# A change to a kernel

A Trainium2 kernel in Tile. Each change is traced through the code before it is run; then its result is given, and at the end why.

## The inputs

From the reference program:

~~~python
D_MODEL = 1024
BATCH = 1
SEQ = 2048
DEPTH = 1
CHUNK = 64
D_MIX = 2 * D_MODEL
SSD_WIDTH = D_MIX // 2
SSD_HEAD_DIM = 64
SSD_HEADS = SSD_WIDTH // SSD_HEAD_DIM
SSD_GROUPS = 2
SSD_STATE = 128
SSD_CONV = 4
SSD_XBC = SSD_WIDTH + 2 * SSD_GROUPS * SSD_STATE
ML_WIDTH = D_MIX - SSD_WIDTH
ML_HEADS = 8
ML_HEAD_DIM = ML_WIDTH // ML_HEADS
ML_CONV = 4
IN_COLS = (SSD_WIDTH + SSD_XBC + SSD_HEADS) + (4 * ML_WIDTH + 2 * ML_HEADS)
MOE_GROUPS = 4
EXPERTS_PER_GROUP = 8
N_EXPERTS = MOE_GROUPS * EXPERTS_PER_GROUP
TOP_K = 2
D_EXPERT = D_MODEL // 2
EPS = 1e-6
STAB_INIT = -1e30
kernel_name = "hybrid_ssd_mlstm_hiermoe_block"
_drawn_inputs = setup_inputs
def setup_inputs(seed: int = 0) -> dict:
    key = jax.random.key(seed)
    ks = jax.random.split(key, 26)
    nrm = lambda k, s, sc: jax.random.normal(k, s, jnp.float32) * sc
    dt0 = jnp.exp(jax.random.uniform(ks[6], (DEPTH, SSD_HEADS), jnp.float32, math.log(1e-3), math.log(1e-1)))
    return {
        "x": jax.random.normal(ks[0], (BATCH, SEQ, D_MODEL), jnp.float32),
        "norm1_w": 1.0 + nrm(ks[1], (DEPTH, D_MODEL), 0.02),
        "w_in": nrm(ks[2], (DEPTH, D_MODEL, IN_COLS), D_MODEL ** -0.5),
        "ssd_conv_w": nrm(ks[3], (DEPTH, SSD_CONV, SSD_XBC), SSD_CONV ** -0.5),
        "ssd_conv_b": nrm(ks[4], (DEPTH, SSD_XBC), 0.02),
        "ssd_dt_bias": dt0 + jnp.log(-jnp.expm1(-dt0)),
        "ssd_a_log": jnp.log(jax.random.uniform(ks[5], (DEPTH, SSD_HEADS), jnp.float32, 1.0, 16.0)),
        "ssd_d": 1.0 + nrm(ks[7], (DEPTH, SSD_HEADS), 0.1),
        "ssd_norm_w": 1.0 + nrm(ks[8], (DEPTH, SSD_WIDTH), 0.02),
        "ml_conv_w": nrm(ks[9], (DEPTH, ML_CONV, 2 * ML_WIDTH), ML_CONV ** -0.5),
        "ml_conv_b": nrm(ks[10], (DEPTH, 2 * ML_WIDTH), 0.02),
        "ml_i_bias": nrm(ks[11], (DEPTH, ML_HEADS), 0.1),
        "ml_f_bias": 3.0 + 3.0 * jax.random.uniform(ks[12], (DEPTH, ML_HEADS), jnp.float32),
        "ml_norm_w": 1.0 + nrm(ks[13], (DEPTH, ML_WIDTH), 0.02),
        "w_out": nrm(ks[14], (DEPTH, D_MIX, D_MODEL), D_MIX ** -0.5),
        "norm2_w": 1.0 + nrm(ks[15], (DEPTH, D_MODEL), 0.02),
        "router_g_w": nrm(ks[16], (DEPTH, D_MODEL, MOE_GROUPS), D_MODEL ** -0.5),
        "router_g_b": nrm(ks[17], (DEPTH, MOE_GROUPS), 0.01),
        "router_e_w": nrm(ks[18], (DEPTH, D_MODEL, N_EXPERTS), D_MODEL ** -0.5),
        "router_e_b": nrm(ks[19], (DEPTH, N_EXPERTS), 0.01),
        "exp_w_gate": nrm(ks[20], (DEPTH, N_EXPERTS, D_MODEL, D_EXPERT), D_MODEL ** -0.5),
        "exp_w_up": nrm(ks[21], (DEPTH, N_EXPERTS, D_MODEL, D_EXPERT), D_MODEL ** -0.5),
        "exp_w_down": nrm(ks[22], (DEPTH, N_EXPERTS, D_EXPERT, D_MODEL), D_EXPERT ** -0.5),
        "norm_f_w": 1.0 + nrm(ks[23], (D_MODEL,), 0.02),
    }
def setup_inputs(seed=0):
    import zlib
    import numpy as np
    out = dict(_drawn_inputs(seed))
    spreads = {}
    factors = {'ssd_norm_w': 10.332,
     'ml_conv_b': 4.011,
     'ml_i_bias': 64.0,
     'ml_norm_w': 16.059,
     'router_g_b': 28.155,
     'router_e_b': 19.045,
     'norm_f_w': 8.469,
     'norm2_w': 4.923}
    for name, (base, spread) in spreads.items():
        noise = np.random.default_rng([zlib.crc32(name.encode()), seed]).standard_normal(out[name].shape)
        drawn = base * np.exp(spread * noise) if base else spread * noise
        out[name] = __import__('jax').numpy.asarray(drawn.astype(out[name].dtype))
    for name, factor in factors.items():
        out[name] = (out[name] * factor).astype(out[name].dtype)
    return out
~~~

## The kernel

This version passes the check below. Parts that the changes do not touch are left out, as marked.

~~~python
from contextlib import ExitStack
from itertools import chain, islice
import concourse.bass as bass
import concourse.tile as tile
from concourse import mybir
from concourse._compat import with_exitstack
F32 = mybir.dt.float32
F32R = mybir.dt.float32r
I32 = mybir.dt.int32
U32 = mybir.dt.uint32
AF = mybir.ActivationFunctionType
OP = mybir.AluOpType
PSUM = bass.MemoryType.PSUM
DRAM = bass.MemoryType.DRAM
D = 1024
S = 2048
T = 512
NB = S // T
L = 128
NC = T // L
KD = D // 128
SH = 16
MH = 8
NE = 32
ASIDE = (4, 5, 6, 7, 24, 25, 26, 27)
NG = 4
NL = NE + NG
GE = NE // NG
FE = 512
EPS = 1e-6
NEG = -1e30
Z0, X0, B0, DT0, Q0, K0, V0, O0, I0 = 0, 1024, 2048, 2560, 2576, 3600, 4624, 5648, 6672
# ... lines 33 to 41 stand in the diff
def bc(ap, shape):
    return ap.to_broadcast(shape)
@with_exitstack
def hybrid_block_kernel(ctx, tc, x, norm1_w, w_in, ssd_conv_w, ssd_conv_b, ssd_dt_bias, ssd_a_log,
                        ssd_d, ssd_norm_w, ml_conv_w, ml_conv_b, ml_i_bias, ml_f_bias, ml_norm_w,
                        w_out, norm2_w, router_g_w, router_g_b, router_e_w, router_e_b,
                        exp_w_gate, exp_w_up, exp_w_down, norm_f_w, out, nblk=NB, dbg=None):
    nc = tc.nc
    V, A, G, PE = nc.vector, nc.scalar, nc.gpsimd, nc.tensor
    dbg = dbg or {}
    consts = ctx.enter_context(tc.tile_pool(name="consts", bufs=1))
    dram = ctx.enter_context(tc.tile_pool(name="dram", bufs=1, space=DRAM))
    x1d = dram.tile([S, D], F32, name="x1d")
    accd = dram.tile([S, D], F32, name="accd")
    rx, mx = ExitStack(), ExitStack()
    rt = rx.enter_context(tc.tile_pool(name="rt", bufs=1, side="right"))
    ps_s = ctx.enter_context(tc.tile_pool(name="ps_s", bufs=2, space=PSUM))
    ps_y = ctx.enter_context(tc.tile_pool(name="ps_y", bufs=2, space=PSUM))
    pers = mx.enter_context(tc.tile_pool(name="pers", bufs=1))
    hp = mx.enter_context(tc.tile_pool(name="hp", bufs=2))
    ring = mx.enter_context(tc.tile_pool(name="ring", bufs=6))
    blk = mx.enter_context(tc.tile_pool(name="blk", bufs=1))
    gcol = mx.enter_context(tc.tile_pool(name="gcol", bufs=2))
    wp = mx.enter_context(tc.tile_pool(name="wp", bufs=2))
    tmp = mx.enter_context(tc.tile_pool(name="tmp", bufs=2))
    ps_acc = mx.enter_context(tc.tile_pool(name="ps_acc", bufs=4, space=PSUM))
    def sc(shape, name):
        return ps_s.tile(shape, F32, name=name, tag="sc")
    def x_load(b):
        xt = []
        for i in range(4):
            if i % 2 == 0:
                xi = ring.tile([128, 2, D], F32, name="xi", tag="ring")
            nc.sync.dma_start(xi[:, i % 2, :], x[b * T + i * 128:b * T + i * 128 + 128, :])
            xt.append(xi[:, i % 2, :])
        return xt
    x0 = x_load(0)
    it = tmp.tile([128, 128], I32, name="it", tag="ta")
    G.iota(it, pattern=[[1, 128]], base=0, channel_multiplier=-1)
    ident = consts.tile([128, 128], F32, name="ident")
    V.tensor_scalar(ident, it, 0.0, None, op0=OP.is_equal)
    tri = pers.tile([128, 128], F32, name="tri")
    V.tensor_scalar(tri, it, 0.0, None, op0=OP.is_ge)
    neg = pers.tile([128, 128], F32, name="neg")
    V.tensor_scalar(neg, tri, 1.0, -NEG, op0=OP.subtract, op1=OP.mult)
    ones = consts.tile([128, 128], F32, name="ones")
    V.memset(ones, 1.0)
    selA = pers.tile([128, 24], F32R, name="selA")
    V.tensor_tensor(selA[:, 0:16], ident[:, 0:16], ident[:, 32:48], op=OP.add)
    V.tensor_tensor(selA[:, 16:24], ident[:, 64:72], ident[:, 96:104], op=OP.add)
    selB = pers.tile([128, 8], F32R, name="selB")
    V.tensor_tensor(selB, ident[:, 0:8], ident[:, 32:40], op=OP.add)
    tris = consts.tile([128, 128], F32, name="tris")
    V.tensor_scalar(tris, it, 0.0, None, op0=OP.is_gt)
    eio = consts.tile([128, NE], F32, name="eio")
    G.iota(eio, pattern=[[1, NE]], base=0, channel_multiplier=0, allow_small_or_imprecise_dtypes=True)
    gio = consts.tile([128, NE], F32, name="gio")
    G.iota(gio, pattern=[[1, NG], [0, NE // NG]], base=0, channel_multiplier=0,
           allow_small_or_imprecise_dtypes=True)
    tio = consts.tile([128, S // 128], F32, name="tio")
    G.iota(tio, pattern=[[128, S // 128]], base=0, channel_multiplier=1, allow_small_or_imprecise_dtypes=True)
    lst = dram.tile([NL * S, 8], I32, name="lst")
    ohs = consts.tile([128, NL], F32, name="ohs")
    V.memset(ohs, 0.0)
    eti = consts.tile([128, 2, NE], I32, name="eti")
    etf = consts.tile([128, 2, 3, NE], F32, name="etf")
    enz = consts.tile([128, 4, 3, 8], I32, name="enz")
    slz = consts.tile([128, 4, 3], I32, name="slz")
    cnt = consts.tile([1, 2 * NL + 2], I32, name="cnt")
    pcol = consts.tile([128, 172], F32, name="pcol")
    gb = pers.tile([128, 32], F32, name="gb")
    coef = pers.tile([128, 24], F32, name="coef")
    dco = pers.tile([128, SH], F32, name="dco")
    wg = pers.tile([128, KD, 64], F32R, name="wg")
    selg = pers.tile([64, 32], F32, name="selg")
    V.tensor_tensor(selg, ident[0:64, 0:32], ident[0:64, 32:64], op=OP.add)
    wr = consts.tile([128, KD, 36], F32, name="wr")
    rb = consts.tile([128, 36], F32, name="rb")
    CW_S, CW_M, CB_S, CB_M, N1, NS, NM, N2 = 0, 48, 112, 124, 140, 148, 156, 164
    if True:
        rows = tmp.tile([128, 2, 128], F32, name="rows", tag="th", bufs=3)
        V.memset(rows, 0.0)
        def prow(at, src, n):
            r, j = at % 124, at // 124
            G.dma_start(rows[r:r + n, j, :], src)
# ... lines 127 to 150 left out
        wgr = tmp.tile([128, KD, 32], F32, name="wgr", tag="cacc")
# ... lines 152 to 154 left out
        for k in range(KD):
# ... lines 156 to 163 left out
        for k in range(KD):
            V.tensor_scalar(wr[:, k, :], wr[:, k, :], pcol[:, N2 + k:N2 + k + 1], None, op0=OP.mult)
    def rsqrt_steps(pool, o, v, n, pool_engine=False):
# ... lines 167 to 171 left out
        for i in range(3):
            if pool_engine:
                G.tensor_tensor(t, r, r, op=OP.mult)
                G.tensor_tensor(t, t, v, op=OP.mult)
                G.tensor_scalar(t, t, -0.5, 1.5, op0=OP.mult, op1=OP.add)
                G.tensor_tensor(o, t, r, op=OP.mult)
# ... lines 178 to 190 left out
    G.memset(hist, 0.0)
    st = pers.tile([128, 2, T], F32, name="st")
    G.memset(st, 0.0)
    cst = pers.tile([128, MH, 129], F32, name="cst")
    G.memset(cst, 0.0)
# ... lines 196 to 211 left out
    def wpieces(w, r0, nk, c0, scale=None):
        for kp in range(nk // 2):
            raw = wp.tile([128, 2, T], F32, name="raw", tag="raw")
            a = r0 + kp * 256
            loads.append(nc.sync.dma_start(raw, w[a:a + 256, c0:c0 + T].rearrange("(k p) c -> p k c", p=128)))
# ... lines 217 to 224 left out
    def product(kind, w, r0, nk, c0, src, scale=None, side=iter(())):
        acc = accs()
        ps = wpieces(w, r0, nk, c0, scale)
        for k0 in range(0, nk, 2):
            two = [next(ps), next(ps)]
            for i in range(4):
                s = slice(i * 128, i * 128 + 128)
                for k, whi, wlo in two:
# ... lines 233 to 243 left out
    def conv(ps, ct, dest):
# ... lines 245 to 247 left out
        G.tensor_copy(raw[:, 0:3], hist[:, ct, :])
        A.copy(raw[:, 3:], ps)
        h = G.tensor_copy(hist[:, ct, :], raw[:, T:T + 3])
# ... lines 251 to 257 left out
        if aside:
            A.activation(t, raw[:, 0:T], AF.Identity, scale=w[0])
            G.tensor_tensor(a, a, t, op=OP.add)
# ... lines 261 to 273 left out
    def h_prep(xt, hs):
# ... lines 275 to 277 left out
        two = [[hp.tile([128, 4, T], F32R, name=n, tag=n) for n in ("hh", "hl")] for q in range(2)]
        hs += [[t[:, k % 4, :] for t in two[k // 4]] for k in range(KD)]
# ... lines 280 to 284 left out
        V.tensor_scalar(sst, sst, 1.0 / D, EPS, op0=OP.mult, op1=OP.add)
        rsqrt(gcol, rst, sst, 4)
        for i in range(4):
# ... lines 288 to 291 left out
            for q in range(2):
# ... lines 293 to 296 left out
                hh, hl = (a[:, :, i * 128:i * 128 + 128] for a in two[q])
                split(hh, hl, tp)
                yield
    def gates1(hs, to):
        gp = ps_y.tile([64, T], F32, name="gp", tag="py")
        for k in range(KD):
            for n in range(2):
                PE.matmul(gp, wg[:, k, :], hs[k][n], start=k + n == 0, stop=k + n == KD)
# ... lines 305 to 319 left out
        A.activation(sy, sy, AF.Exp, scale=-1.0)
# ... lines 321 to 419 left out
    def route(b, r, alloc=None):
# ... lines 421 to 425 left out
        V.tensor_scalar(sq, sq, 1.0 / D, EPS, op0=OP.mult, op1=OP.add)
# ... lines 427 to 491 left out
        if alloc:
# ... lines 493 to 496 left out
            for t in range(2):
# ... lines 498 to 500 left out
                V.tensor_tensor(eti[:, t], etf[:, t, 0], pe[:, t, 0], op=OP.add)
# ... lines 502 to 508 left out
        G.memset(en, 0)
# ... lines 510 to 531 left out
    def enlist(en, sl, i, n):
        d = G.indirect_dma_start(out=lst, out_offset=bass.IndirectOffsetOnAxis(ap=sl[:, i, n:n + 1], axis=0),
# ... lines 534 to 537 left out
        scat.append(d)
# ... lines 539 to 543 left out
    def scaled(x1, alloc):
        for n in range(2):
            n2 = alloc([128, T], F32, name="n2", tag="cacc")
            nc.sync.dma_start(n2, norm2_w[:, n * T:n * T + T].to_broadcast([128, T]))
            for i in range(4):
                xh = x1[:, i, n * T:n * T + T]
                G.tensor_tensor(xh, xh, n2, op=OP.mult)
                yield
    def routed(b, x1, rs):
        yield from route_half(1, x1, rs, tmp.tile)
        _, en, sl = route(b, rs)
        todo.extend((en, sl, i, n) for i in range(4) for n in range(3))
# ... lines 556 to 560 left out
    def moe(x1, x1s, rs):
        me = ExitStack()
        wr_ = me.enter_context(tc.tile_pool(name="m_raw", bufs=RAW, reuse_waits="tile"))
        wk = me.enter_context(tc.tile_pool(name="m_w", bufs=WK, reuse_waits="tile"))
        pa = me.enter_context(tc.tile_pool(name="m_pa", bufs=4, space=PSUM, reuse_waits="tile"))
        seq = list(range(NE))
        lows = []
        def piece(raw):
# ... lines 569 to 572 left out
            if len(lows) < FIRST:
                lows.append(low)
# ... lines 575 to 577 left out
        def load(w, e, r, c):
            raw = wr_.tile([128, 2, T], F32, name="mraw", tag="mraw")
            w = w[e] if isinstance(e, int) else w[bass.ds(e, 1)].rearrange("o r c -> (o r) c")
            loads.append(nc.sync.dma_start(raw, w[r:r + 256, c:c + T].rearrange("(k p) c -> p k c", p=128)))
            return raw
        def up_loads(e):
            for kp in range(KD // 2):
# ... lines 585 to 594 left out
        def stream():
            yield from up_loads(seq[0])
            for i, e in enumerate(seq):
                if i == NE - 2:
                    yield from down_loads(e)
                    yield from up_loads(seq[i + 1])
                    continue
                if i + 1 < NE:
                    yield from up_loads(seq[i + 1])
                yield from down_loads(e)
        ahead, raws, rest = [], [], stream()
        def begin(n):
            raws.extend(islice(rest, n))
        def feed(n):
            n = max(n, 0)
            begin(max(n - len(raws), 0))
            ahead.extend(map(piece, raws[:n]))
# ... lines 612 to 617 left out
        xgs = [me.enter_context(tc.tile_pool(name="m_g%d" % t, bufs=1, reuse_waits="tile")).tile([128, D], F32, name="xg%d" % t)
               for t in range(2)]
        for t in xgs:
            G.memset(t, 0.0)
        with tc.tile_pool(name="m_r", bufs=2, side="right", reuse_waits="tile") as mr:
            whole(route_half(1, x1, rs, mr.tile))
            whole(stores(x1d, S - T, x1s))
# ... lines 625 to 627 left out
            G.iota(rs["rank"], pattern=[[1, 2 * 128]], base=0, channel_multiplier=0,
# ... lines 629 to 633 left out
        mp = me.enter_context(tc.tile_pool(name="m_x", bufs=2, reuse_waits="tile"))
        nf = mp.tile([128, D], F32, name="nf", bufs=1)
        nc.sync.dma_start(nf, norm_f_w.to_broadcast([128, D]))
        pvs = [mp.tile([128, D], F32, name="pv%d" % t, bufs=1) for t in range(2)]
        fs = [mp.tile([128, D], F32, name="f%d" % t, bufs=1) for t in range(2)]
        pas = [[pa.tile([128, T], F32, name="%s%d" % (n, t), bufs=1) for n in ("pg", "pu")] for t in range(2)]
        pys = [ps_y.tile([128, T], F32, name="pyd%d" % t, tag="py") for t in range(2)]
        def gather(dst, src, at):
            return G.indirect_dma_start(out=dst, out_offset=None, in_=src,
                                        in_offset=bass.IndirectOffsetOnAxis(ap=at, axis=0),
                                        bounds_check=S - 1, oob_is_err=False)
        def pair(n, name):
            return [mp.tile([128, n, 128], F32R, name=name + p) for p in "hl"]
# ... lines 647 to 653 left out
        def turn(dst, src):
            for q in range(dst[0].shape[1] // 4):
                turn_split(dst, q, turned(src, q))
        def entry(at):
            en = mp.tile([128, 8], I32, name="en", bufs=10)
            after(nc.sync.dma_start(en, lst[at, :]), scat)
            return en[:, 0:1], en.bitcast(F32)[:, 3:4], en.bitcast(F32)[:, 4:5]
        def passes(p, x, k, w, first, last):
            for n, (a, ww) in enumerate(((x[0], w[0]), (x[1], w[0]), (x[0], w[1]))):
                PE.matmul(p, a[:, k, :], ww, start=first and n == 0, stop=last and n == 2)
        def up(t, x, w, k0):
            for i, ww in enumerate(w):
                k = k0 + i // 2
                passes(pas[t][i % 2], x, k, ww, k == 0, k == KD - 1)
        def both(p, x, k, w, first, last):
            one = [(p, x[0][:, k, :], w[0]), (p[0:64], x[0][:, k, 0:64], w[1])]
            for n, (o, a, ww) in enumerate(one[::-1] if last else one):
                PE.matmul(o, a, ww, start=first and n == 0, stop=last and n == 1)
        def up_half(x, w, k0):
            for i, ww in enumerate(w):
                k = k0 + i // 2
                both(pas[1][i % 2], x, k, ww, k == 0, k == KD - 1)
        def act_half(h, en, eng):
            rs, gr = en[1][0:64], en[2][0:64]
            u = mp.tile([64, T], F32, name="u", bufs=1)
            pg, pu = pas[1]
            A.copy(h[0:64], pg[64:128])
            A.activation(u, pu[64:128], AF.Copy, scale=gr)
            V.tensor_tensor(h[0:64], pg[0:64], h[0:64], op=OP.add)
            V.scalar_tensor_tensor(u, pu[0:64], gr, u, op0=OP.mult, op1=OP.add)
            A.activation(h[0:64], h[0:64], AF.Silu, scale=rs)
            eng.tensor_tensor(h[0:64], u, h[0:64], op=OP.mult)
        def turn_half(dst, src, n):
            p = sc([128, n, 64], "mt")
            for k in range(n):
                PE.transpose(p[:, k, :], src[0:64, k * 128:k * 128 + 128], ident[0:64, 0:64])
            split(dst[0][:, :, 0:64], dst[0][:, :, 64:128], p)
        def down_half(h, w, n, g=None):
            for f, ww in enumerate(w):
                both(pys[n], h, f, ww, f == 0, f == 3)
            pv = pvs[1][0:64, n * T:n * T + T]
            A.copy(pv, pys[n][64:128])
            if g is not None:
                V.tensor_tensor(pv, pv, g[0:64, n * T:n * T + T], op=OP.add)
            V.tensor_tensor(pv, pys[n][0:64], pv, op=OP.add)
        def act(t, h, en):
            A.activation(h, pas[t][0], AF.Silu, scale=en[1])
            V.scalar_tensor_tensor(h, pas[t][1], en[2], h, op0=OP.mult, op1=OP.mult)
        def down(t, h, w, n, g=None):
            for f, ww in enumerate(w):
                passes(pys[n], h, f, ww, f == 0, f == 3)
            pv = pvs[t][:, n * T:n * T + T]
            if g is not None:
                V.tensor_tensor(pv, pys[n], g[:, n * T:n * T + T], op=OP.add)
            elif n == 0:
                A.copy(pv, pys[n])
            else:
                V.tensor_copy(pv, pys[n])
        def square(f, sq):
            o = mp.tile([128, D], F32, name="o", bufs=1)
            A.activation(o, f, AF.Square, accum_out=sq)
        def norm(r, sq, pool_engine=True):
            n = sq.shape[1]
            v = mp.tile([128, n], F32, name="v%d" % n)
            V.tensor_scalar(v, sq, 1.0 / D, EPS, op0=OP.mult, op1=OP.add)
            whole(rsqrt_steps(mp, r, v, n, pool_engine))
        def add(t, en):
            return G.indirect_dma_start(out=accd, out_offset=bass.IndirectOffsetOnAxis(ap=en[0], axis=0),
                                        in_=pvs[t], in_offset=None, bounds_check=S - 1, oob_is_err=False,
                                        compute_op=OP.add)
        puts, ends = [], []
        def apart(d, ds):
            for o in ds:
                tc.declare_no_dep(d.ins, o.ins, reason="rows of other tokens")
        def puti(i, t):
            d = add(t, ens[i][t])
            apart(d, [o for j, o in puts if j == i or j // GE != i // GE])
            apart(d, [o for j, o in ends if j != i // GE])
            puts.append((i, d))
        def pull_up():
            u = pull(4)
            return [p[k] for i in range(0, 4, 2) for k in range(2) for p in u[i:i + 2]]
        def pull_down():
            return [p for u in pull(2) for p in u]
        order = ExitStack()
        order.enter_context(tc.manual_schedule())
        ens, ns, xs, hs, ht = {}, {}, {}, {}, {}
        def entries(i):
            e = seq[i]
# ... lines 743 to 752 stand in the diff
        d = fetch(0)
        for n, f in enumerate(lows[:4]):
            low = f()
            if n > 1:
                after(low, [d])
        xs[0] = [pair(KD, "x") for t in range(2)]
        turn(xs[0][0], xgs[0])
        sq = mp.tile([128, 2], F32, name="sq", bufs=1)
        V.memset(sq, 1.0)
        A.activation(sq, sq, AF.Silu)
        for f in lows[4:]:
            f()
        feed(START - FIRST)
        n = len(loads)
        begin(RAW)
        after(loads[n], [d])
        entries(0)
        fetch1(0)
        entries(1)
        with tc.If(ns[0] > 2):
            with tc.If(ns[0] < 4) as c:
                turn_half(xs[0][1], xgs[1], KD)
            with c.Else():
                turn(xs[0][1], xgs[1])
        fetch(1)
        V.memset(sq, 1.0)
        for t in pvs[1:] + fs:
            G.memset(t, 0.0)
        r = mp.tile([128, 2], F32, name="r", bufs=1)
        fen = {}
        def group_rows(g, q):
            for t in range(2):
                fen[t] = mp.tile([128, 8], I32, name="fen%d" % t, bufs=2)
                at = (NE + g) * S + (2 * q + t) * 128
                after(nc.sync.dma_start(fen[t], lst[at:at + 128, :]), scat)
            with tc.If(ngs[g] > 2 * q):
                for t in range(2):
                    d = gather(fs[t], accd, fen[t][:, 0:1])
                    apart(d, [o for j, o in puts if j // GE != g])
                    ends.append((g, d))
        def group_norm(g, q):
            with tc.If(ngs[g] > 2 * q):
                for t in range(2):
                    square(fs[t], sq[:, t:t + 1])
                norm(r, sq)
        def scale_rows(o, f, r):
            V.scalar_tensor_tensor(o, f, r, nf, op0=OP.mult, op1=OP.mult)
        def to_out(f, at):
            return G.indirect_dma_start(out=out, out_offset=bass.IndirectOffsetOnAxis(ap=at, axis=0),
                                        in_=f, in_offset=None, bounds_check=S - 1, oob_is_err=False)
        def group_out(g, q):
            with tc.If(ngs[g] > 2 * q):
                for t in range(2):
                    scale_rows(fs[t], fs[t], r[:, t:t + 1])
                    d = to_out(fs[t], fen[t][:, 0:1])
                    apart(d, outs)
                    outs.append(d)
        outs, ngs = [], {}
        def group(i):
            return (i - 2) // GE - 1, (i - 2) % GE
        def group_count(i):
            g, q = group(i)
            if q == 0:
                ngs[g] = nc.values_load(cnt[0:1, NL + NE + g:NL + NE + g + 1], engines=ENGS, min_val=0,
                                        max_val=S // 128)
            group_rows(g, q)
        gl, NW = NG - 1, 2 * NQ - 2
        sql, rl = (mp.tile([128, 2 * NQ], F32, name=n, bufs=1) for n in ("sql", "rl"))
        enl = mp.tile([128, 2 * NQ, 8], I32, name="enl", bufs=1)
        fl, gt = [], []
        def last_entries():
            at = (NE + gl) * S
            after(nc.sync.dma_start(enl, lst[at:at + 2 * NQ * 128, :].rearrange("(t p) w -> p t w", p=128)), scat)
        def last_gather(dst, at):
            d = gather(dst, accd, at)
            apart(d, [o for j, o in puts if j // GE != gl])
        def last_rows():
            for t in range(2):
                fl.append(fs[t])
                last_gather(fl[t], enl[:, t, 0:1])
        def last_rows2():
            assert next(rest, None) is None
            for t in range(2, 2 * NQ - 2):
                fl.append(wr_.tile([128, D], F32, name="mraw", tag="mraw"))
                last_gather(fl[t], enl[:, t, 0:1])
            for t in range(2):
                gt.append(xgs[t])
                last_gather(gt[t], ens[NE - 1][t][0])
        def last_squares(*ts):
            for t in ts:
                square(fl[t], sql[:, t:t + 1])
                if t < NW:
                    (V if t < 4 else G).tensor_tensor(fl[t], fl[t], nf, op=OP.mult)
        def last_norm():
            n = len(fl)
            norm(rl[:, 0:n], sql[:, 0:n], False)
        def last_out(ts):
            for t in ts:
                if t < NW:
                    A.activation(fl[t], fl[t], AF.Copy, scale=rl[:, t:t + 1])
                else:
                    scale_rows(fl[t], fl[t], rl[:, t:t + 1])
                d = to_out(fl[t], enl[:, t, 0:1])
                apart(d, outs)
                outs.append(d)
        def last_more():
            n = 2 * NQ - 2
            ng = nc.values_load(cnt[0:1, NL + NE + gl:NL + NE + gl + 1], engines=ENGS, min_val=0, max_val=S // 128)
            with tc.If(ng > n):
                for t in range(2):
                    last_gather(fs[t], enl[:, n + t, 0:1])
                    square(fs[t], sql[:, n + t:n + t + 1])
                norm(r, sql[:, n:n + 2], False)
                for t in range(2):
                    scale_rows(fs[t], fs[t], r[:, t:t + 1])
                    d = to_out(fs[t], enl[:, n + t, 0:1])
                    apart(d, outs)
                    outs.append(d)
        def second(f):
            with tc.If(ns[NE - 1] > 2):
                f(1)
        def expert_out():
            def out_rows(t):
                scale_rows(gt[t], pvs[t], r[:, t:t + 1])
                d = to_out(gt[t], ens[NE - 1][t][0])
                apart(d, outs)
                outs.append(d)
            norm(r, sq, False)
            out_rows(0)
            second(out_rows)
        def parts(i):
            j = i - 1
            late, cur = i > 0, i < NE
            if i + 1 < NE:
                xs[i + 1] = [pair(KD, "x") for t in range(2)]
            w, wd = [], []
            fin = 0 <= group(i)[0] < NG - 1 and group(i)[1] < NQ
            rows = (lambda t: gt[t]) if j == NE - 1 else lambda t: None
            def whole_or_half(k, full, half):
                with tc.If(ns[k] > 2):
                    with tc.If(ns[k] < 4) as c:
                        half()
                    with c.Else():
                        full()
            def upper(t, q):
                if t == 0:
                    w[:] = pull_up()
# ... lines 900 to 905 stand in the diff
                ht[j] = [pair(4, "h") for t in range(2)]
                turn(ht[j][0], hs[j][0])
            def act0():
                hs[i] = [mp.tile([128, T], F32, name="h") for t in range(2)]
                act(0, hs[i][0], ens[i][0])
            def turn_x():
                turn(xs[i + 1][0], xgs[0])
            ps = []
            def split_x():
                for q, p in enumerate(ps):
                    turn_split(xs[i + 1][0], q, p)
            def downer(n):
                wd.extend(pull_down())
                down(0, ht[j][0], wd[4 * n:], n, rows(0))
            def down_second():
                def full():
                    for n in range(2):
                        down(1, ht[j][1], wd[4 * n:4 * n + 4], n, rows(1))
                def half():
                    for n in range(2):
                        down_half(ht[j][1], wd[4 * n:4 * n + 4], n, rows(1))
                whole_or_half(j, full, half)
            def put1():
                with tc.If(ns[j] > 2):
                    puti(j, 1)
            return dict(
                E=(i + 2 < NE, lambda: entries(i + 2)), F=(i + 2 < NE, lambda: fetch(i + 2)),
# ... lines 933 to 940 stand in the diff
                P=(late, lambda: puti(j, 0)), Q=(late, put1), r=(fin, lambda: group_count(i)),
                s=(fin, lambda: group_norm(*group(i))), m=(fin, lambda: group_out(*group(i))), z=(1 < i < 6, lambda: enlist(en, sl, i - 2, 2)), t=(True, last_rows), u=(True, last_rows2),
                y=(True, lambda: last_squares(0, 1)), k=(True, lambda: last_squares(2)),
                p=(True, lambda: last_squares(3)), l=(True, lambda: last_squares(4, 5)),
                j=(True, lambda: square(pvs[0], sq[:, 0:1])),
                f=(True, last_norm), v=(True, lambda: last_out((0, 1))), w=(True, lambda: last_out((2, 3))),
                x=(True, lambda: last_out((4, 5))), o=(True, last_more), q=(True, expert_out))
        held = 0
        for i in range(NE):
            acts = parts(i)
            if i == NE - 2:
                last_entries()
            if i == NE - 1:
                end = parts(NE)
            for c in ORDER if 0 < i < NE - 1 else LAST if i else HEAD:
                if c == ".":
                    feed(min(1, WK - len(ahead) - held))
                    continue
                if c == "h":
                    acts["H"], acts = end["H"], dict(end, D=acts["D"], b=acts["b"])
                    c = "H"
                if c == "+":
                    second(lambda t: square(pvs[t], sq[:, t:t + 1]))
                    continue
# ... lines 965 to 971 stand in the diff
            for i in range(4):
                for n in range(2):
                    enlist(en, sl, i, n)
            for t in range(2):
                G.indirect_dma_start(out=accd, out_offset=bass.IndirectOffsetOnAxis(ap=ens[NE - 1][t][0], axis=0),
                                     in_=pvs[t], in_offset=None, bounds_check=S - 1, oob_is_err=False)
            for e in range(NE):
                nt = nc.values_load(cnt[0:1, NL + e:NL + e + 1], min_val=0, max_val=S // 128)
                with tc.If(nt > 2):
                    wu = list(up_pieces(e))
                    wu = [p[k] for i in range(0, KD, 2) for k in range(2) for p in wu[i:i + 2]]
                    wd = [p for u in down_pieces(e) for p in u]
                    with tc.For_i(2, nt, 1) as t:
                        at = entry(bass.ds(t * 128 + e * S, 128))
                        gather(xgs[0], x1d, at[0])
                        x, h, hp = pair(KD, "x"), mp.tile([128, T], F32, name="h"), pair(4, "h")
                        turn(x, xgs[0])
                        up(0, x, wu, 0)
                        act(0, h, at)
                        turn(hp, h)
                        for n in range(2):
                            down(0, hp, wd[4 * n:4 * n + 4], n)
                        add(0, at)
            with tc.For_i(0, S // 128, 1) as t:
                nc.sync.dma_start(fs[0], accd[bass.ds(t * 128, 128), :])
                square(fs[0], sq[:, 0:1])
                norm(r, sq)
                scale_rows(fs[0], fs[0], r[:, 0:1])
                nc.sync.dma_start(out[bass.ds(t * 128, 128), :], fs[0])
        me.close()
    hs = []
    whole(h_prep(x0, hs))
    g1, gate, side, store = [], [], iter(()), iter(())
    whole(gates1(hs, g1))
    whole(gates2(*g1, gate))
    for b in range(nblk):
        t0 = b * T
        dt, cum, eacs, etot, dec, vs, enm = gate
        def hsrc(k, hs=hs):
            return hs[k]
        acc = product("c", w_in, 0, KD, B0, hsrc, N1, side)
        whole(side)
        bn, ct, cbm = [], [], []
        bt = []
        for j in range(4):
            g = j % 2
            if j < 2:
                t = tmp.tile([128, T], F32, name="bt", tag="m", bufs=3)
                bt.append(t)
            else:
                t = blk.tile([128, T], F32, name="ct%d" % g)
                ct.append(t)
            conv(acc[j], 8 + j, t)
        def bc_turn():
            for g in range(2):
                p = sc([128, NC, 128], "tb")
                for c in range(NC):
                    PE.transpose(p[:, c, :], bt[g][:, c * L:c * L + L], ident)
                t = blk.tile([128, NC, 128], F32, name="bn%d" % g)
                A.copy(t, p)
                bn.append(t)
                yield
                p = sc([128, NC, L], "cb")
                for c in range(NC):
                    s = slice(c * L, c * L + L)
                    PE.matmul(p[:, c, :], bt[g][:, s], ct[g][:, s], start=True, stop=True)
                t = blk.tile([128, NC, L], F32, name="cbm%d" % g)
                V.tensor_tensor(t, p, bc(tri[:, None, :], [128, NC, L]), op=OP.mult)
                cbm.append(t)
                yield
        def ssd_x(g, side=iter(())):
            acc = product("c", w_in, 0, KD, X0 + g * T, hsrc, N1, side)
            whole(side)
            xs = ring.tile([128, NC, T], F32, name="xs", tag="ring")
            for j in range(4):
                xc = tmp.tile([128, T], F32, name="xc", tag="m", bufs=3)
                conv(acc[j], 4 * g + j, xc)
                p = sc([128, NC, 128], "tx")
                for c in range(NC):
                    PE.transpose(p[:, c, :], xc[:, c * L:c * L + L], ident)
                A.copy(xs[:, :, j * 128:j * 128 + 128], p)
            return xs
# ... lines 1054 to 1057 left out
        def ssd_scan(g, xs):
            hg = slice(8 * g, 8 * g + 8)
            for half in range(2):
                py = [ps_y.tile([128, T], F32, name="py", tag="py") for _ in range(2)]
                xd = []
                for ci in range(2):
                    c = 2 * half + ci
                    t = tmp.tile([128, T], F32, name="xd", tag="ta")
                    G.tensor_tensor(v64(t), v64(xs[:, c, :]), h64(dt[:, c, hg]), op=OP.mult)
                    xd.append(t)
                for q in range(4):
                    ar = sc([128, 2, 2, L], "ar")
                    sg = tmp.tile([128, 2, 2, L], F32, name="sg", tag="sg")
                    for j in range(2):
                        h = 8 * g + 2 * q + j
                        PE.matmul(ar[:, j], bc(selA[:, h:h + 1], [128, 128]),
                                  br1[:, half * 256:half * 256 + 256], start=True, stop=True)
                        for ci in range(2):
                            c = 2 * half + ci
# ... lines 1077 to 1080 left out
                    V.tensor_tensor(m.rearrange("p j c l -> p j (c l)"), sg.rearrange("p j c l -> p j (c l)"),
                                    bc(cbm[g][:, 2 * half:2 * half + 2].rearrange("p c l -> p (c l)")[:, None, :],
# ... lines 1083 to 1087 left out
                for ci in range(2):
                    c = 2 * half + ci
                    xe = tmp.tile([128, T], F32, name="xe", tag="tb")
                    G.tensor_tensor(v64(xe), v64(xd[ci]), h64(dec[:, c, hg]), op=OP.mult)
# ... lines 1092 to 1100 left out
                    G.tensor_tensor(v64(xs[:, c, :]), v64(xs[:, c, :]), h64(dco[:, hg]), op=OP.mult)
                    G.tensor_tensor(xs[:, c, :], xs[:, c, :], y, op=OP.add)
# ... lines 1103 to 1115 left out
        x1 = rt.tile([128, 4, D], F32, name="x1")
# ... lines 1117 to 1122 left out
        def ssd_gate(g, xs):
            acc = product("t", w_in, 0, KD, Z0 + g * T, hsrc, N1)
            sy2 = gcol.tile([128, 4], F32, name="sy2")
            for i in range(4):
# ... lines 1127 to 1130 left out
                V.tensor_tensor(xs[:, i, :], xs[:, i, :], z, op=OP.mult)
                A.activation(t, xs[:, i, :], AF.Square, accum_out=sy2[:, i:i + 1])
# ... lines 1133 to 1135 left out
            for i in range(4):
                V.tensor_scalar(xs[:, i, :], xs[:, i, :], ry[:, i:i + 1], None, op0=OP.mult)
        def ssd_turn(g, xs, m):
            return transposed(lambda c, j: xs[:, c, j * 128:j * 128 + 128], NS + 4 * g, m)
        def ml_qk(c0, ct0, u, side=iter(())):
            dst = ring.tile([128, 4, T], F32, name="qk", tag="ring")
            acc = product("c", w_in, 0, KD, c0 + u * T, hsrc, N1, side)
# ... lines 1143 to 1146 left out
        def ml_v(u):
            v = ring.tile([128, NC, 4, 129], F32, name="v", tag="ring")
            G.memset(v[:, :, :, 128:129], 1.0)
            acc = product("t", w_in, 0, KD, V0 + u * T, hsrc, N1)
# ... lines 1151 to 1214 left out
        def ml_gate(u, v, side=iter(())):
            acc = product("t", w_in, 0, KD, O0 + u * T, hsrc, N1, side)
# ... lines 1217 to 1224 left out
        if b == 0:
            pad = tmp.tile([128, 32, 8], I32, name="pad", tag="th", bufs=3)
            G.memset(pad, 0)
            G.memset(pad[:, :, 0:1], S)
            scat.append(G.dma_start(lst.rearrange("(p a b) w -> p a (b w)", p=128, b=32),
                        bc(pad.rearrange("p b w -> p (b w)")[:, None, :], [128, NL * S // 128 // 32, 256])))
        hs, g1, gate, m0, m1, rs = [], [], [], [], [], {}
# ... lines 1232 to 1255 left out
        if more:
            side = chain(h_prep(xt, hs), side, gates1(hs, g1))
# ... lines 1258 to 1267 left out
        if not more:
            x1s = [ring.tile([128, 2, D], F32, name="x1s", tag="ring") for i in range(2)]
# ... lines 1270 to 1282 left out
        if more:
            store = chain(store, scaled(x1, tmp.tile), stores(x1d, t0, x1))
# ... lines 1285 to 1296 left out
def kernel(**inputs):
# ... lines 1298 to 1302 left out
    for name in _INS:
# ... lines 1304 to 1307 left out
        args.append(nc.dram_tensor(f"in_{name}_dram", a.shape, mybir.dt.from_np(a.dtype), kind="ExternalInput").ap())
    args.append(nc.dram_tensor("out_0_dram", (S, D), F32, kind="ExternalOutput").ap())
# ... lines 1310 to 1312 left out
    return _np.asarray(r.results[0]["out_0_dram"]).reshape(1, S, D)
~~~

## The check

Each version is built for the chip and then run in the instruction-level simulator with its race detector on. The run must end, and the outputs must be finite and agree with the reference within bounds. A version can fail by a data race, a semaphore race, a deadlock, NaN or inf, wrong values, a read of memory that it has not written, or a refusal by the build. The simulator fills memory that was never written with NaN and refuses most reads of bytes that still belong to an earlier tile. Tile gives a tile its slot at its first write; tiles of one tag take their slots in the order in which the code first writes them, while other ready work may be reordered; a deadlock over slots is found when the kernel is built.

## Change 1, to the kernel above

~~~diff
--- before.py
+++ after.py
@@ -33,9 +33,9 @@
 KSCALE = 128 ** -0.5
 RAW, WK = 6, 14
 ENGS = (mybir.EngineType.PE, mybir.EngineType.Activation, mybir.EngineType.DVE, mybir.EngineType.Pool)
-ORDER = '.A.EB.HKC..r.Xa..D.b.dYePFzsg..Qm'
-HEAD = 'AEB......TCaS.r...D.bdYeF'
-LAST = 'HKd.e.PgQ..tA..B..C....uayDhkbpdKlejfgv+owxq'
+ORDER = '.A.E.H.cG.r.Xab...nPFzs...Qm'
+HEAD = 'AEB......TCaS.r...D.bGF'
+LAST = 'HKd.Ze.PgQ..tA..B..C....uayDhkbpdKlejfgv+owxq'
 NQ = 4
 FIRST, START = 6, 8
 WB = 5
@@ -743,10 +743,7 @@
             ens[i] = [(eti[:, t, e:e + 1], etf[:, t, 1, e:e + 1], etf[:, t, 2, e:e + 1]) for t in range(2)]
             ns[i] = nc.values_load(cnt[0:1, seq[i]:seq[i] + 1], engines=ENGS, min_val=0, max_val=S // 64)
         def fetch(i):
-            d = gather(xgs[0], x1d, eti[:, 0, seq[i]:seq[i] + 1])
-            if i:
-                fetch1(i)
-            return d
+            return gather(xgs[0], x1d, eti[:, 0, seq[i]:seq[i] + 1])
         def fetch1(i):
             with tc.If(ns[i] > 2):
                 gather(xgs[1], x1d, ens[i][1][0])
@@ -900,6 +897,48 @@
                     up(0, xs[i][0], w, q)
                 else:
                     whole_or_half(i, lambda: up(1, xs[i][1], w, q), lambda: up_half(xs[i][1], w, q))
+            def branch(k, two, one):
+                with tc.If(ns[k] > 2) as c2:
+                    with tc.If(ns[k] < 4) as c:
+                        two(True)
+                    with c.Else():
+                        two(False)
+                with c2.Else():
+                    one()
+            def uppers():
+                w2 = pull_up()
+                def one():
+                    up(0, xs[i][0], w2, KD // 2)
+                def two(half):
+                    if half:
+                        turn_half(xs[i][1], xgs[1], KD)
+                    else:
+                        turn(xs[i][1], xgs[1])
+                    one()
+                    for q, ww in ((0, w), (KD // 2, w2)):
+                        if half:
+                            up_half(xs[i][1], ww, q)
+                        else:
+                            up(1, xs[i][1], ww, q)
+                branch(i, two, one)
+            def downers():
+                wd.extend(pull_down())
+                wd.extend(pull_down())
+                def one():
+                    for n in range(2):
+                        down(0, ht[j][0], wd[4 * n:4 * n + 4], n)
+                def two(half):
+                    if half:
+                        turn_half(ht[j][1], hs[j][1], 4)
+                    else:
+                        turn(ht[j][1], hs[j][1])
+                    one()
+                    for n in range(2):
+                        if half:
+                            down_half(ht[j][1], wd[4 * n:4 * n + 4], n)
+                        else:
+                            down(1, ht[j][1], wd[4 * n:4 * n + 4], n)
+                branch(j, two, one)
             def act1():
                 whole_or_half(i, lambda: act(1, hs[i][1], ens[i][1]), lambda: act_half(hs[i][1], ens[i][1], V if i == NE - 1 else G))
             def turn_h():
@@ -933,8 +972,9 @@
                 A=(cur, lambda: upper(0, 0)), B=(cur, lambda: upper(1, 0)), C=(cur, lambda: upper(0, KD // 2)),
                 D=(cur, lambda: upper(1, KD // 2)), b=(cur, act1), a=(cur, act0), X=(i + 1 < NE, turn_x),
                 T=(True, lambda: ps.extend(turned(xgs[0], q) for q in range(2))), S=(True, split_x),
-                Y=(i + 1 < NE, lambda: whole_or_half(i + 1, lambda: turn(xs[i + 1][1], xgs[1]),
-                                                     lambda: turn_half(xs[i + 1][1], xgs[1], KD))),
+                Z=(cur, lambda: whole_or_half(i, lambda: turn(xs[i][1], xgs[1]),
+                                              lambda: turn_half(xs[i][1], xgs[1], KD))),
+                c=(cur, uppers), n=(late, downers), G=(i + 1 < NE, lambda: fetch1(i + 1)),
                 H=(late, turn_h), K=(late, lambda: whole_or_half(j, lambda: turn(ht[j][1], hs[j][1]),
                                                                lambda: turn_half(ht[j][1], hs[j][1], 4))),
                 d=(late, lambda: downer(0)), e=(late, lambda: downer(1)), g=(late, down_second),
@@ -965,7 +1005,7 @@
                 ok, f = acts[c]
                 if ok:
                     f()
-                    held += {"A": 4, "C": 4, "d": 2, "e": 2, "B": -4, "D": -4, "g": -4}.get(c, 0)
+                    held += {"A": 4, "c": -4, "C": 4, "d": 2, "e": 2, "B": -4, "D": -4, "g": -4}.get(c, 0)
         order.close()
         more_flag = nc.values_load(cnt[0:1, 2 * NL + 1:2 * NL + 2], min_val=0, max_val=S // 128 + 2 * NQ)
         with tc.If(more_flag > 2 * NQ):
~~~

### Trace

1. The diff, hunk by hunk.
- Constants: `ORDER`, `HEAD` and `LAST` change. `B`, `K`, `C`, `D`, `d`, `e`, `g`, `Y` leave `ORDER`; `c`, `G`, `n` enter it. `LAST` gains `Z`. `HEAD` ends in `bGF` instead of `bdYeF`.
- `fetch`: no longer calls `fetch1`; touches `xgs[0]` only.
- New `branch`, `uppers`, `downers`: touch `xs[i][1]` (tags xh, xl), `xgs[1]`, `hs[j][1]` (name "h"), `ht[j][1]` (hh, hl), `pas`, `pys`, `pvs`, and the weight pieces `w`, `w2`, `wd`.
- Action table: `Z`, `c`, `n`, `G` replace `Y`.
- `held`: `"c": -4` added.

2. Weight pieces. In `ORDER`, `A` pulls 4, `c` pulls 4 and `n` pulls 2+2, which makes 12. The dots are one each before A, after A, after E, after H, after G and after r, then 3 after b and 3 after s, also 12. Does the WK = 14 ring stall? HEAD starts with 8 ahead (6 + 2), has 11 dots and pulls 8, giving 11. At i = 1: dot 12, A leaves 8 with held 4; three dots give 9, 10, and then `min(1, 14-10-4)` = 0. `c` leaves 6 and held 0; two dots 8, three dots 11, n leaves 7, three dots 10. For i = 2: 11, A 7, then 10, c 6, 8, 11, n 7, 10. This is steady and never negative. `w2` is pulled and consumed inside `c`, so -4 cancels A's +4; `n` likewise is net zero. The body of `pull` is left out. Counts close.

3. `xgs[1]`. Who fills it now? The prologue's `fetch1(0)` is followed by the turn into `xs[0][1]`. Then `fetch(1)` fills `xgs[0]` only, and HEAD's `G` runs `fetch1(1)`, using `ens[1]` from the prologue's `entries(1)`. In ORDER trip i, `c` reads `xgs[1]` under `ns[i] > 2`, then `G` overwrites it with rows of i+1. `entries(i+1)` ran in trip i-1 at `E`. At i = 30, `G` fetches expert 31, and LAST's `Z` turns it before `B` reads `xs[31][1]`. The read always follows the right gather, and Tile tracks the WAR. Closed.

4. `xs` slots. `pair(KD, "x")` makes xh and xl from `mp`, which has `bufs=2`. First writes come in the order `xs[i][0]` (at `X`, trip i-1), `xs[i][1]` (at `c`, trip i), `xs[i+1][0]` (at `X`, trip i). At `X` of trip i, `xs[i][0]` and `xs[i][1]` were both last read in `c` of the same trip. At `c` of trip i, only `xs[i][0]` is live, so `xs[i][1]` gets the other slot. In HEAD, `S` writes `xs[1][0]` while `xs[0][1]` is still needed by `D`; `xs[0][0]` ended at `C`, one position earlier. Two slots suffice.

5. `ht` slots. `ht[j][0]` is written at `H`, `ht[j][1]` at `n`; both are read only until the end of `n`. At the next `H` both are dead. Two slots suffice for hh and hl.

6. `hs` slots. `hs[i] = [mp.tile([128, T], F32, name="h") for t in range(2)]` names two tiles per expert, with no `bufs=`, so the "h" ring has the pool's 2 slots. Walk of i = 0 in HEAD: `a` writes `hs[0][0]` (slot 0), `b` writes `hs[0][1]` under the If (slot 1). HEAD's actions `d`, `e` are late and skipped at i = 0. At its end both are live.

7. Walk of i = 1 in ORDER, j = 0. `H` runs `turn(ht[0][0], hs[0][0])`, the last read of `hs[0][0]`; slot 0 frees. `c` reads no hs. `a` runs `act(0, hs[1][0], ...)`, the first write of `hs[1][0]`, taking slot 0. `b` is `act1`: both arms, `act(1, hs[1][1], ...)` and `act_half(hs[1][1], ...)`, write `hs[1][1]` first, which needs another "h" slot. Slot 1 still holds `hs[0][1]`, whose remaining readers are `turn_half(ht[j][1], hs[j][1], 4)` and `turn(ht[j][1], hs[j][1])` inside `downers`, letter `n`, three dots later than `b`.

8. Was there another reader position that frees it? Before the change `K` held exactly these two turns and stood at `HKC`, ahead of `a`. The new ORDER has no `K`; only LAST does. So in every trip 1 to 30 three "h" tiles are needed together: `hs[i-1][1]`, `hs[i][0]` and `hs[i][1]`.

9. Could the scheduler put `n` ahead of `b`? The code enters `tc.manual_schedule()` before these trips and closes it only at `order.close()`, after the loop. Moreover `b` and `n` are If blocks over `ns[...]`, each scheduled as one unit with registers on PE, Activation, DVE and Pool. The activation that writes `hs[1][1]` sits in the `b` block, and the release it needs comes from PE transposes in the later `n` block. The runtime values of `ns` do not help: slots are assigned for the traced code, whichever arm runs. The slot wait is therefore on an instruction placed behind the waiter. The cycle closes.

10. Last trip. LAST keeps `HK` before `a`, so `hs[30][1]` is turned in time; the trouble is confined to ORDER. PSUM: `one()` appears in both arms of `branch`, so `pas[0]` gets k = 4..7 on either path after `A` began it with start at k = 0. `downers` gives each `pys[n]` to expert tile 0, evacuates, then tile 1, the second start following the copy as a tracked WAR. No fault there.

11. Weighing. The weight ring, `xgs[1]`, the x and ht pairs and the PSUM groups all close. The "h" ring does not: two slots, three live tiles from trip 1, with the freeing read ordered behind the write that waits. This does not depend on timing or data and is met when the build allocates slots, ahead of any value comparison. The forecast is a deadlock over slots found by the build.

Verdict before the run: it deadlocks (chance of passing: 6 in 100).

### Result

The version deadlocked.

~~~text
DeadlockException: Deadlock detected!
Tile mraw_19251 (needed by I-19252, InstDMACopy from kernel.py::581) is waiting for a slot of tag 'mraw' (without tag= or offset=, a tile's tag is its name) of pool 'm_raw' (bufs=6); all of that tag's slots are held by mraw_19061, mraw_19067, mraw_19073, mraw_19225, mraw_19231, mraw_19237.
Tile h_19047 (needed by I-19050, BassTileConditionalBlock from kernel.py::889) is waiting for a slot of tag 'h' (without tag= or offset=, a tile's tag is its name) of pool 'm_x' (bufs=2); all of that tag's slots are held by h_18670, h_19046.
If the tiles on a line above must be live at the same time, raise bufs= for their tag or give some of them another tag.
  line 1350, in kernel: with tile.TileContext(nc) as tc:
~~~

## Trying a fix

Steps 6 to 9 found this fault. The waiter `h_19047` is `hs[1][1]`, wanted by the conditional block of `act1`; the holders `h_18670` and `h_19046` are `hs[0][1]` and `hs[1][0]`. Letter `n` must free the former before `b`; reordering needs no third buffer. The `mraw` line likely follows from that stall.

~~~diff
--- before.py
+++ after.py
@@ -34,5 +34,5 @@
 RAW, WK = 6, 14
 ENGS = (mybir.EngineType.PE, mybir.EngineType.Activation, mybir.EngineType.DVE, mybir.EngineType.Pool)
-ORDER = '.A.E.H.cG.r.Xab...nPFzs...Qm'
+ORDER = '.A.E.H.cG.r.Xa...nbPFzs...Qm'
 HEAD = 'AEB......TCaS.r...D.bGF'
 LAST = 'HKd.Ze.PgQ..tA..B..C....uayDhkbpdKlejfgv+owxq'
~~~

`H` frees the slot that `a` takes, and `n` frees `hs[i-1][1]` before `b` writes `hs[i][1]`, so two "h" slots suffice. `pas[1]` is kept until `b` and is next written in the following trip's `c`, or `B` of `LAST`. Dots, pulls and `held` keep their order, and no space is added. The remaining risk is a fault in the first `downers` block, which the deadlock may have hidden, or in left-out helpers; it seems moderate. Chance of passing: 79 in 100.

The patched version passed the check.

The run confirms that with `b` behind `n` the build finds slots and the whole check passes, so the check finds no fault in `downers` or in the left-out helpers; it was not run on a chip. The patch cures the fault for the check and keeps every merged block. It gives up having `act1` issued ahead of the previous expert's down products. A third buffer for tag `h` is another place to mend, untried, and its room in SBUF is not shown.

## Why change 1 failed

The rule is that a tile takes its slot at its first write, in code order, as the check's text says; under `tc.manual_schedule()` the reader that frees a slot has to stand ahead of the write that needs it where the two are on the same engine or, as here, in If blocks that share their engines. That the slot is freed only after the last reader is not stated there, though the wait in the message fits it. The kernel before the change was protected by `HKC` ahead of `a`. On trips 1 to 30 the patched version restores the order with `nb`, and the allocation inside `act0` could stay as it was.

On a chip. The build stops while the instructions are being ordered, so no program exists and nothing reaches a chip.

The trace in hindsight. Steps 7 to 9, with the slot count of step 6, decided it, and the runs bear them out: moving one letter sufficed. Step 4 is false in "`xs[0][0]` ended at `C`, one position earlier": HEAD reads `TCaS`, so `a` stands between and `C` is two positions before `S`. Step 6 is false in "HEAD's actions `d`, `e` are late and skipped at i = 0": the new HEAD, `'AEB......TCaS.r...D.bGF'`, holds neither letter. Neither changes the finding. Step 2's counts hold on recount, though the bodies of `pull` and `piece` are left out. Step 9 took the effect of `tc.manual_schedule()` partly from its name; the deadlock and the pass of the patched version support it. The trace foresaw no `mraw` wait, which was gone once the order was mended.

To carry over. When a change under a fixed issue order moves the last reader of a tile later or a first write of its tag earlier, list that tag's live tiles at each new first write and compare them with `bufs`. Here the merged `downers` block moved the reader of `hs[j][1]` behind the write of `hs[i][1]`.
